# A change to a kernel

A Trainium2 kernel in raw Bass. Each change is traced through the code before it is run; then its result is given, and at the end why.

## The inputs

From the reference program:

~~~python
D_MODEL = 1024
BATCH = 1
SEQ = 1024
DEPTH = 1
DEC_BATCH = 8
DEC_SEQ = 4
PAST_LEN = 256
PAGE_SIZE = 128
N_META = 16
ATT_WIDTH = D_MODEL // 2
POOL_WIDTH = D_MODEL - ATT_WIDTH
N_ATT_HEADS = 4
HEAD_DIM = ATT_WIDTH // N_ATT_HEADS
QK_DIM = HEAD_DIM // 2
ROPE_DIM = QK_DIM // 4
ROPE_THETA = 500000.0
POOL_WINDOWS = (2, 4, 8, 16)
N_POOL_GROUPS = len(POOL_WINDOWS)
POOL_GROUP_DIM = POOL_WIDTH // N_POOL_GROUPS
POOL_STATE = max(POOL_WINDOWS) - 1
IN_WIDTH = 3 * ATT_WIDTH + POOL_WIDTH
N_KEYS = 128
N_EXPERTS = N_KEYS * N_KEYS
PEER_HEADS = 8
PEER_QDIM = 256
PEER_HALF = PEER_QDIM // 2
PEER_TOPK = 16
PEER_BLOCK = 128
Q_BLOCK = 128
EPS = 1e-6
NEG = -1e30
kernel_name = 'hymba_diffattn_pool_peer_step'
_drawn_inputs = setup_inputs
def setup_inputs(seed: int = 0) -> dict:
    key = jax.random.key(seed)
    ks = jax.random.split(key, 26)
    f32 = jnp.float32
    n_pages = PAST_LEN // PAGE_SIZE
    n_pool = (DEC_BATCH * n_pages * 5) // 4
    nrm = lambda k, s, sc: jax.random.normal(k, s, f32) * sc
    gain = lambda k, s: 1.0 + 0.05 * jax.random.normal(k, s, f32)
    perm = jax.random.permutation(ks[5], n_pool)[:DEC_BATCH * n_pages]
    return {
        'x_prompt': nrm(ks[0], (BATCH, SEQ, D_MODEL), 1.0),
        'x_sample': nrm(ks[1], (DEC_BATCH, DEC_SEQ, D_MODEL), 1.0),
        'cache_k': nrm(ks[2], (DEPTH, n_pool, PAGE_SIZE, N_ATT_HEADS, 2 * QK_DIM), 1.0),
        'cache_v': nrm(ks[3], (DEPTH, n_pool, PAGE_SIZE, N_ATT_HEADS, HEAD_DIM), 1.0),
        'state_pool': nrm(ks[4], (DEPTH, DEC_BATCH, POOL_STATE, POOL_WIDTH), 1.0),
        'page_table': perm.reshape(DEC_BATCH, n_pages).astype(jnp.int32),
        'meta_tokens': nrm(ks[6], (N_META, D_MODEL), 1.0),
        'norm1_g': gain(ks[7], (DEPTH, D_MODEL)),
        'w_in': nrm(ks[8], (DEPTH, D_MODEL, IN_WIDTH), D_MODEL ** -0.5),
        'q_norm_g': gain(ks[9], (DEPTH, QK_DIM)),
        'k_norm_g': gain(ks[10], (DEPTH, QK_DIM)),
        'lambda_q1': nrm(ks[11], (DEPTH, QK_DIM), 0.1),
        'lambda_k1': nrm(ks[12], (DEPTH, QK_DIM), 0.1),
        'lambda_q2': nrm(ks[13], (DEPTH, QK_DIM), 0.1),
        'lambda_k2': nrm(ks[14], (DEPTH, QK_DIM), 0.1),
        'subln_g': gain(ks[15], (DEPTH, HEAD_DIM)),
        'w_pool': nrm(ks[16], (DEPTH, N_POOL_GROUPS, POOL_GROUP_DIM, POOL_GROUP_DIM), POOL_GROUP_DIM ** -0.5),
        'b_pool': nrm(ks[17], (DEPTH, N_POOL_GROUPS, POOL_GROUP_DIM), 0.02),
        'pool_scale': gain(ks[18], (DEPTH, POOL_WIDTH)),
        'w_out': nrm(ks[19], (DEPTH, D_MODEL, D_MODEL), D_MODEL ** -0.5),
        'norm2_g': gain(ks[20], (DEPTH, D_MODEL)),
        'w_query': nrm(ks[21], (DEPTH, D_MODEL, PEER_HEADS * PEER_QDIM), D_MODEL ** -0.5),
        'sub_keys': nrm(ks[22], (DEPTH, PEER_HEADS, 2, N_KEYS, PEER_HALF), PEER_HALF ** -0.5),
        'w_u': nrm(ks[23], (DEPTH, N_EXPERTS, D_MODEL), D_MODEL ** -0.5),
        'w_v': nrm(ks[24], (DEPTH, N_EXPERTS, D_MODEL), 0.3),
    }
def setup_inputs(seed=0):
    import zlib
    import numpy as np
    out = dict(_drawn_inputs(seed))
    spreads = {}
    factors = {'b_pool': 3.407}
    for name, (base, spread) in spreads.items():
        noise = np.random.default_rng([zlib.crc32(name.encode()), seed]).standard_normal(out[name].shape)
        drawn = base * np.exp(spread * noise) if base else spread * noise
        out[name] = __import__('jax').numpy.asarray(drawn.astype(out[name].dtype))
    for name, factor in factors.items():
        out[name] = (out[name] * factor).astype(out[name].dtype)
    return out
~~~

## The kernel

This version passes the check below. Parts that the changes do not touch are left out, as marked.

~~~python
import math
from contextlib import ExitStack
import concourse.bass as bass
from concourse import mybir
import numpy as np
F32 = mybir.dt.float32
BF16 = mybir.dt.bfloat16
I32 = mybir.dt.int32
U32 = mybir.dt.uint32
ALU = mybir.AluOpType
ACT = mybir.ActivationFunctionType
AX = mybir.AxisListType
P = 128
D = 1024
DC = D // P
ATT = 512
HEADS = 4
QK = 64
ROPE = QK // 4
HALF = ROPE // 2
INW = 3 * ATT + 512
META = 16
SEQ = 1024
SEQS = 8
NEW = 4
PAST = 256
PAGE = 128
PAGES = PAST // PAGE
TILES = 9
LAST = TILES - 1
TAIL = META + SEQ - LAST * P
ROWS8 = TAIL + SEQS * NEW
KEYS = LAST * P
KTW = KEYS + ROWS8
WINDOWS = (2, 4, 8, 16)
STATE = 15
PH = 8
NK = 128
TOPK = 16
GROUPS = 2 * PH
PICKS = PH * TOPK
NEXP = NK * NK
EPS = 1e-6
NEG = -1e30
LAM_INIT = 0.8 - 0.6 * math.exp(-0.3 * 0)
GRP = 4
SW = PAST + ROWS8
FOLD = 64
ROWSF = FOLD + ROWS8
TOPU = 10
SN, DN = 7, 5
KVBUF = 3
EARLY = 1
QPICKS = 2 * TOPK
SIDE = [*range(2, 42, 3), *range(42, 54, 2)]
SIDE_LAG = 2
def aside(t, k):
    return 0 < t < LAST and k in SIDE
def steps_of(t):
    return PICKS if t < LAST else PICKS // 2
DIAGS = [(t, k) for t in range(TILES) for k in range(steps_of(t)) if not aside(t, k)]
DIAG_AT = {tk: i for i, tk in enumerate(DIAGS)}
def keys_of(t):
    return min(t + 1, LAST) * P
def blocks_of(t):
    return keys_of(t) // P
class Plan:
    def __init__(self, head0=1, headw=8, scores=(0, 1, 4, 5), scale=(5, 9), exp=(5, 9), combine=(11, 12),
                 flip=(11, 13, 13), evac=(13, 15, 15), values=(15, 16, 17, 18), tops=None):
        self.head0, self.headw, self.scores, self.scale, self.exp = head0, headw, scores, scale, exp
        self.combine, self.flip, self.evac, self.values = combine, flip, evac, values
        self.att = head0 + (HEADS - 1) * headw + values[-1] + 2
        self.squares, self.norm = self.att + 2, self.att + 4
        self.flip_att = self.norm
        self.evac_att = self.flip_att + 2
        self.project = self.flip_att + 2
        self.residual = self.project + DC
        self.x1 = self.project + DC + 3
        self.flip_x1 = (self.x1 - 1, self.x1 + 1)
        self.evac_x1 = (self.x1 + 1, self.x1 + 3)
        self.power, self.r2 = self.x1 + 2, self.x1 + 5
        self.route = self.x1 + 2
        last = [self.route + DC // 2 - 1 + DC * q for q in range(4)]
        self.take = tuple(a + 2 for a in last)
        self.top = self.take[0] + 2
        self.tops = PICKS - 3 - self.top if tops is None else tops
        self.gate = self.top + self.tops
        self.sample0, self.samplew = 0, 20
        self.sample_out = self.sample0 + self.samplew * SEQS // GRP
    def head(self, k, at, h):
        return [i for i, a in enumerate(at) if k == self.head0 + self.headw * h + a]
    def projects(self, k):
        u = 2 * (k - self.project)
        return (u, u + 1) if 0 <= u < 2 * DC else ()
    def routes(self, k):
        u = 2 * (k - self.route)
        if 0 <= u < DC:
            return u, u + 1
        u = DC + k - self.route - DC // 2
        return (u,) if DC <= u < 4 * DC else ()
    def choice(self, k):
        return [divmod(i, TOPU) for i in range(4 * TOPU) if k == self.top + i * self.tops // (4 * TOPU)]
def plan_of(t):
    first = Plan(head0=0, headw=4, scores=(0, 0, 0, 0), scale=(0, 0), exp=(0, 0), combine=(2, 2), flip=(2, 2, 2),
                 evac=(2, 2, 2), values=(3, 3, 3, 3), tops=40)
    second = Plan(head0=33, headw=4, scores=(0, 0, 2, 2), scale=(1, 3), exp=(2, 3), combine=(4, 4), flip=(5, 5, 5),
                  evac=(5, 5, 5), values=(6, 6, 6, 6))
    last = Plan(headw=10, scores=(0, 1, 4, 7), scale=(5, 10), exp=(11, 11), combine=(13, 14), flip=(13, 15, 17),
                evac=(15, 17, 19), values=(18, 19, 20, 21))
    return first if t == 0 else second if t == 1 else last if t == LAST else Plan()
PLAN = [plan_of(t) for t in range(TILES)]
RESIDUAL = [16] + [PLAN[t + 1].residual for t in range(1, LAST)] + [16]
class Counter:
    def __init__(self, eng):
        self.eng, self.count = eng, {}
    def __call__(self, sem, more=1):
        self.count[sem] = self.count.get(sem, 0) + more
        return self.count[sem]
    def settle(self):
        for sem, n in self.count.items():
            self.eng.sem_inc(sem, -n)
        self.count = {}
def build(nc, x, xT, g1T, w_in, gqk, cs, mt, mst, state, w_pool, b_poolT, scaleT, wqT, skT, g2T, g2b, lams,
          rows01, w_out, subT, mask, mext, msam, ktc, vc, pages, wuv, iota,
          y_all, k_all, v_all, p_last, state_old):
    with ExitStack() as ctx:
        def sb(name, n, dt=F32):
            return ctx.enter_context(nc.sbuf_tensor(name, [P, n], dt))
        def pb(name, n):
            return ctx.enter_context(nc.psum_tensor(name, [P, n], F32))
        def sem(name):
            return ctx.enter_context(nc.semaphore(name))
        sam_dram = nc.dram_tensor("sam_dram", [P, ATT], F32).ap()
        qp_dram = nc.dram_tensor("qp_dram", [TILES, P, 1024], F32).ap()
        big1 = sb("big1", 16384)
        big2 = sb("big2", 16384)
        KT = sb("KT", HEADS * KTW)
        V = sb("V", TILES * ATT)
        work = sb("work", 4096)
# ... lines 140 to 150 left out
        idx = [sb("idx0", PICKS, I32), sb("idx1", PICKS, I32)]
# ... lines 152 to 155 left out
        iota16 = sb("iota16", TOPK)
# ... lines 157 to 168 left out
        def part(lo, n):
            return big2[:, lo:lo + n]
        hxT = [part(0, 1024), part(1024, 1024)]
        hx = [part(2048, 1024), part(3072, 1024)]
        hqk = [part(4096, 1024), part(5120, 1024)]
        hsq = part(6144, 1024)
        hgqk = part(7168, 1024)
        hp = [part(8192, 512), part(8704, 512)]
        hdT = part(9216, 512)
        hqp = [part(9728, 1024), part(10752, 1024)]
        hmt = [part(11776, 1024), part(12800, 1024)]
        hcs = [part(13824, ROPE), part(13840, ROPE)]
        hwp = part(13856, 512)
        hst = part(14368, 512)
        hmst = part(14880, 512)
        hrope = part(15392, 512)
        hg1 = part(15904, DC)
        e0, e1, aT, x1n = (work[:, a:a + 1024] for a in (0, 1024, 2048, 3072))
        e_first = [work[:, 2560:2688], work[:, 2688:2816]]
        scores = work[:, 0:2048].rearrange("p (g n) -> p g n", g=GROUPS)
        cand = work[:, 0:2048].rearrange("p (h n) -> p h n", h=PH)
        onehot = work[:, 0:2048].rearrange("p (h k j) -> p h k j", h=PH, k=TOPK)
        skT_sb = work[:, 0:2048].rearrange("p (j n) -> p j n", j=GROUPS)
        qT = qpw[:, 0:512].rearrange("p (h n) -> p h n", h=HEADS)
        pyT = qpw[:, 512:1024].rearrange("p (g n) -> p g n", g=HEADS)
        sv = qpw[:, 0:256].rearrange("p (g k) -> p g k", g=GROUPS)
        si = qpw[:, 256:512].bitcast(U32).rearrange("p (g k) -> p g k", g=GROUPS)
        sif = qpw[:, 512:768].rearrange("p (g k) -> p g k", g=GROUPS)
        tv = qpw[:, 768:896].rearrange("p (h k) -> p h k", h=PH)
        tpos = qpw[:, 896:1024].bitcast(U32).rearrange("p (h k) -> p h k", h=PH)
        mask_sb = maskw[:, :].bitcast(BF16)
        posa, posb, pick1, pick2 = (maskw[:, a:a + PICKS] for a in (0, 128, 256, 384))
        ex0, ex1, exT = ext[:, 0:ROWS8], ext[:, ROWS8:2 * ROWS8], ext[:, 2 * ROWS8:]
        QZ = diag[:, 0:P * (1 + HEADS)]
        AZ = slot5[:, 0:P * (1 + 3 * HEADS)]
        PT = slot5[:, P * (1 + 3 * HEADS):2 * D].rearrange("p (k n) -> p k n", k=3)
        Ps = sam[:, 0:SW]
# ... lines 206 to 210 left out
        def col(i, n=1):
            return sm[:, i:i + n]
        ss1, rs1, ss16, rs16 = col(0), col(1), col(4, 16), col(20, 16)
        eps = col(36)
# ... lines 215 to 225 left out
        Y = pb("Y", 1024)
        S0 = pb("S0", 1024)
        S1 = pb("S1", 1024)
        T = pb("T", 512)
        O = pb("O", 512)
        H = S1
# ... lines 232 to 237 left out
        pe_own, act_own, dve_own, pool_own = sem("pe_own"), sem("act_own"), sem("dve_own"), sem("pool_own")
# ... lines 239 to 293 left out
        proj_ready = sem("proj_ready")
        x1_ready, x1_sq = sem("x1_ready"), sem("x1_sq")
        rs2_ready, r2_ready = sem("rs2_ready"), sem("r2_ready")
        route_ready, sc_ready = sem("route_ready"), sem("sc_ready")
        route_free = sem("route_free")
        gexp_in, gexp_out = sem("gexp_in"), sem("gexp_out")
        kv_free = sem("kv_free")
        kv_in = [sem(f"kv_in{i}") for i in range(KVBUF)]
        sam_in = sem("sam_in")
        sam_min, sam_exp, sam_a = sem("sam_min"), sem("sam_exp"), sem("sam_a")
        sam_store, sam_kept = sem("sam_store"), sem("sam_kept")
        add_free, add_in = sem("add_free"), sem("add_in")
        qz_ready, qz_free = sem("qz_ready"), sem("qz_free")
        pt_ready = sem("pt_ready")
        idx_ready = sem("idx_ready")
        row_free = [sem(f"row_free{s}") for s in range(SN)]
        row_landed = [sem(f"row_landed{s}") for s in range(SN)]
        dot_ready = sem("dot_ready")
        diag_ready = sem("diag_ready")
        y_ready = sem("y_ready")
        y_free = sem("y_free")
        y_store = sem("y_store")
        y_stored = sem("y_stored")
        x1n_read = sem("x1n_read")
        gate_ready = sem("gate_ready")
        amp_ready = sem("amp_ready")
        sum_ready = sem("sum_ready")
        block = ctx.enter_context(nc.Block())
        def exp_of(c, t):
            return e_first[c] if t == 0 else [e0, e1][c][:, 0:keys_of(t)]
        def bank_of(c, t):
            return S0[:, 512 * c:512 * c + P] if t == 0 else S0[:, 0:keys_of(t)]
        def tile_rows(t):
            return P if not isinstance(t, int) or t < LAST else ROWS8
        @block.sync
        def _(sp):
            n = Counter(sp)
            def head_load(t, par):
                sp.wait_ge(in_free, n(in_free))
                sp.dma_start(hxT[par], xT[t]).then_inc(xT_in[par], 16)
                sp.dma_start(hx[par], x[t]).then_inc(x_in[par], 16)
                sp.dma_start(hcs[par], cs[t]).then_inc(cs_in[par], 16)
                sp.dma_start(hmt[par], mt[t]).then_inc(mt_in[par], 16)
            def head_store(t, par):
                r = tile_rows(t)
                sp.wait_ge(k_store, n(k_store))
                sp.dma_start(k_all[t][0:r, :], hqk[par][0:r, 512:1024]).then_inc(stored, 16)
                sp.wait_ge(v_store, n(v_store))
                sp.dma_start(v_all[t][0:r, :], V3[0:r, t, :]).then_inc(stored, 16)
                if r < P:
                    sp.dma_start(p_last, hp[par][0:r, :]).then_inc(stored, 16)
                sp.wait_ge(qp_store, n(qp_store, 2))
                sp.dma_start(qp_dram[t], hqp[par]).then_inc(stored, 16)
                sp.wait_ge(stored, n(stored, 64 if r < P else 48))
                sp.sem_inc(qk_free, 1)
            sp.dma_start(hg1, g1T).then_inc(c_pool, 16)
            head_load(0, 0)
            for c in range(DC):
                sp.dma_start(w_in_sb[:, :, c, :], w_in[c].rearrange("p (q n) -> p q n", q=4)).then_inc(c_w_in[c], 16)
                if c == 3:
# ... lines 354 to 361 left out
                    sp.dma_start(g2w[:, :], g2b).then_inc(c_dve, 16)
                    sp.dma_start(iota16[:, :], iota).then_inc(c_dve, 16)
            sp.dma_start(hwp, w_pool).then_inc(c_pe, 16)
            sp.dma_start(hst[0:SEQS * STATE, :], state).then_inc(c_pe, 16)
# ... lines 366 to 384 left out
            def a_load(t):
                sp.wait_ge(a_over, n(a_over))
                sp.dma_start(mask_sb, mask[t]).then_inc(mask_in, 16)
                sp.dma_start(qpw[:, :], qp_dram[t]).then_inc(qp_in, 16)
            def x_load(t):
                sp.wait_ge(x_free, n(x_free))
                sp.dma_start(e1, x[t]).then_inc(x1_in, 16)
# ... lines 392 to 408 left out
            def y_out(t):
                r = tile_rows(t)
                sp.wait_ge(y_store, n(y_store))
                sp.dma_start(y_all[t][0:r, :], (aT if r == P else e0)[0:r, :]).then_inc(stored, 16)
                sp.wait_ge(stored, n(stored, 16))
                sp.sem_inc(y_stored, 1)
# ... lines 415 to 431 left out
        def _(pool):
            n = Counter(pool)
            pool.memset(ident[:, :], 0.0).then_inc(pool_own, 1)
            pool.memset(hp[1], 0.0).then_inc(p0_ready, 1)
            pool.wait_ge(pool_own, n(pool_own))
            pool.affine_select(out=ident[:, :], in_=ident[:, :], compare_op=ALU.not_equal, fill=1.0,
                               base=0, pattern=[[-1, P]], channel_multiplier=1).then_inc(pool_own, 1)
            pool.wait_ge(pool_own, n(pool_own))
            pool.memset(fold_id[:, :], 0.0).then_inc(pool_own, 1)
            pool.wait_ge(pool_own, n(pool_own))
            for base in (0, -FOLD):
                pool.affine_select(out=fold_id[:, :], in_=fold_id[:, :], compare_op=ALU.not_equal, fill=1.0,
                                   base=base, pattern=[[-1, ROWS8]], channel_multiplier=1).then_inc(pool_own, 1)
                pool.wait_ge(pool_own, n(pool_own))
            pool.sem_inc(ident_pe, 1)
            pool.sem_inc(ident_act, 1)
            pool.wait_ge(c_pool, n(c_pool, 16))
            n.settle()
            def head(par):
                pool.wait_ge(xT_in[par], n(xT_in[par], 16))
                v = hxT[par].rearrange("p (c n) -> p c n", c=DC)
                pool.tensor_tensor(v, v, hg1.unsqueeze(2).to_broadcast([P, DC, P]), ALU.mult).then_inc(pool_own, 1)
                pool.wait_ge(pool_own, n(pool_own))
                pool.sem_inc(xg_ready, 1)
            with pool.Fori(0, LAST // 2):
                head(0)
                head(1)
                n.settle()
            head(0)
            pool.sem_inc(head_over, 1)
            n.settle()
            def gather(t, k):
                s = (t * PICKS + k) % SN
                if t < LAST and k % QPICKS == 0:
                    pool.wait_ge(idx_ready, n(idx_ready))
                if t == LAST and k == 0:
                    pool.wait_ge(idx_ready, n(idx_ready, 5))
                pool.wait_ge(row_free[s], n(row_free[s]))
                pool.indirect_dma_start(ring[s], None, wuv,
                                        bass.IndirectOffsetOnAxis(ap=idx[t % 2][:, k:k + 1], axis=0)
                                        ).then_inc(row_landed[s], 16)
            for t in range(TILES):
                for k in range(PICKS if t < LAST else PICKS // 2):
                    gather(t, k)
        @block.tensor
        def _(pe):
            n = Counter(pe)
            def head(par, first=False, last=False):
                pe.wait_ge(xg_ready, n(xg_ready))
                if first:
                    pe.wait_ge(z_free, n(z_free, 4))
                    for c in range(DC):
                        pe.wait_ge(c_w_in[c], n(c_w_in[c], 16))
                        for q in range(4):
                            mm = pe.matmul(zbank[q], hxT[par][:, c * P:(c + 1) * P], w_in_sb[:, q, c, :],
                                           start=(c == 0), stop=(c == DC - 1), skip_group_check=True)
                            if c == DC - 1:
                                mm.then_inc(z_ready, 1)
                else:
                    for q in range(4):
                        pe.wait_ge(z_free, n(z_free))
# ... lines 493 to 537 left out
            def fold(j):
                if j % 4 == 0:
                    pe.wait_ge(wq_in[j // 4], n(wq_in[j // 4], 16))
                pe.wait_ge(fold_free, n(fold_free))
                for c in range(DC):
                    mm = pe.matmul(fold_bank[j % 2][:, c * P:(c + 1) * P], wqT_sb[:, j, c * P:(c + 1) * P],
                                   skT_sb[:, j, :], start=True, stop=True)
                mm.then_inc(fold_ready, 1)
# ... lines 546 to 617 left out
            def sample_flip():
                pe.wait_ge(sam_a, n(sam_a))
                pe.wait_ge(t_free, n(t_free))
                pe.transpose(T[:, 0:P], Ps[:, 0:P], ident[:, :])
                pe.transpose(T[:, P:2 * P], Ps[:, P:2 * P], ident[:, :])
                pe.transpose(T[0:ROWS8, 2 * P:3 * P], Ps[:, 2 * P:SW], ident[:, :]).then_inc(t_ready, 1)
# ... lines 624 to 641 left out
            def flip_att():
                pe.wait_ge(att_ready, n(att_ready))
                pe.wait_ge(t_free, n(t_free))
                for h in range(HEADS):
                    mm = pe.transpose(T[:, h * P:(h + 1) * P], att[:, h * P:(h + 1) * P], ident[:, :])
                mm.then_inc(t_ready, 1)
            def project(u):
                c, m = divmod(u, 2)
                if u == 0:
                    pe.wait_ge(t_evac, n(t_evac))
                    pe.wait_ge(s_free, n(s_free))
                lhs = aT[:, c * P:(c + 1) * P] if c < HEADS else pyT[:, c - HEADS, :]
                mm = pe.matmul(S0[:, m * 512:(m + 1) * 512], lhs, w_out_sb[:, c, m * 512:(m + 1) * 512],
                               start=(c == 0), stop=(c == DC - 1), skip_group_check=True)
                if u == 2 * DC - 1:
                    mm.then_inc(proj_ready, 1)
            def flip_x1(m):
                if m == 0:
                    pe.wait_ge(x1_ready, n(x1_ready))
                pe.wait_ge(t_free, n(t_free))
                for i in range(4):
                    b = 4 * m + i
                    mm = pe.transpose(T[:, i * P:(i + 1) * P], x1n[:, b * P:(b + 1) * P], ident[:, :])
                mm.then_inc(t_ready, 1)
# ... lines 666 to 710 left out
            def g_step(t, k, w, steps):
# ... lines 712 to 714 left out
                if not aside(t, k):
# ... lines 716 to 718 left out
                    for m in range(2):
                        mm = pe.matmul(Y[0:w, m * 512:(m + 1) * 512], diag[:, d * P:d * P + w],
                                       v_ring[s][:, m * 512:(m + 1) * 512],
                                       start=(k == 0), stop=(k == steps - 1), skip_group_check=True)
                    mm.then_inc(row_free[s] if k < steps - 1 else y_ready, 1)
                if k == RESIDUAL[t]:
                    if 0 < t < LAST:
# ... lines 726 to 741 left out
        def _(act):
# ... lines 743 to 789 left out
            def exps(c, t):
                last = t == LAST
                act.wait_ge(nm_ready, n(nm_ready))
                e = exp_of(c, t)
                act.activation(e, e, ACT.Exp, scale=-1.0, bias=nm[:, c:c + 1],
                               accum_out=sums[:, c:c + 1]).then_inc(act_own, 1)
                if last:
                    act.activation([ex0, ex1][c], [ex0, ex1][c], ACT.Exp, scale=-1.0, bias=nm[:, c:c + 1],
                                   accum_out=sums[:, 2 + c:3 + c]).then_inc(act_own, 1)
                act.wait_ge(act_own, n(act_own, 2 if last else 1))
                if c == 0:
                    act.sem_inc(exp_ready, 1)
            def evac(dst, src):
                act.wait_ge(t_ready, n(t_ready))
                act.activation(dst, src, ACT.Copy).then_inc(act_own, 1)
                act.wait_ge(act_own, n(act_own))
                act.sem_inc(t_free, 1)
                act.sem_inc(t_evac, 1)
# ... lines 808 to 898 left out
            def quarter_exp(q):
                ks = slice(2 * TOPK * q, 2 * TOPK * (q + 1))
                act.wait_ge(gexp_in, n(gexp_in))
                act.activation(gate[0][:, ks], gate[0][:, ks], ACT.Exp).then_inc(gexp_out, 1)
            for k in range(PICKS):
                a_part(k, 0)
# ... lines 905 to 914 left out
        def _(dve):
# ... lines 916 to 929 left out
            for i in range(2):
                dve.tensor_tensor_reduce(out=att[:, i * 128:i * 128 + QK], in0=att[:, i * 128:i * 128 + QK],
                                         in1=att[:, i * 128 + QK:(i + 1) * 128], scale=1.0, scalar=0.0,
                                         op0=ALU.mult, op1=ALU.add, accum_out=lamt[:, i:i + 1]).then_inc(dve_own, 1)
                dve.wait_ge(dve_own, n(dve_own))
            dve.sem_inc(lam_ready, 1)
            dve.sem_inc(a_over, 1)
            n.settle()
            def head(par, t):
# ... lines 939 to 942 left out
                qk3 = qk.rearrange("p (g n) -> p g n", g=16)
                dve.tensor_tensor(hsq, qk, qk, ALU.mult).then_inc(dve_own, 1)
                dve.wait_ge(dve_own, n(dve_own))
                dve.tensor_reduce(ss16, hsq.rearrange("p (g n) -> p g n", g=16), AX.X, ALU.add).then_inc(ss16_ready, 1)
                dve.wait_ge(rs16_ready, n(rs16_ready))
                dve.reciprocal(rs16, rs16).then_inc(dve_own, 1)
# ... lines 949 to 951 left out
                dve.wait_ge(dve_own, n(dve_own))
                dve.tensor_tensor(qk, qk, hgqk, ALU.mult).then_inc(dve_own, 1)
                dve.wait_ge(dve_own, n(dve_own))
                dve.wait_ge(cs_in[par], n(cs_in[par], 16))
# ... lines 956 to 959 left out
                for to, u, w in zip(tmp, (a, b, b, a), (cos, sin, cos, sin)):
                    dve.tensor_tensor(to, u, w, ALU.mult).then_inc(dve_own, 1)
                dve.wait_ge(dve_own, n(dve_own, 4))
                dve.tensor_tensor(a, tmp[0], tmp[1], ALU.subtract).then_inc(dve_own, 1)
                dve.tensor_tensor(b, tmp[2], tmp[3], ALU.add).then_inc(dve_own, 1)
                dve.wait_ge(dve_own, n(dve_own, 2))
                dve.sem_inc(qk_ready, 1)
# ... lines 967 to 974 left out
                for g in range(4):
                    dve.tensor_scalar(hqp[par][:, 512 + g * P:512 + (g + 1) * P], pyp[:, g * P:(g + 1) * P],
                                      bpT[:, g:g + 1], scT[:, g:g + 1], ALU.add, ALU.mult).then_inc(dve_own, 1)
                dve.wait_ge(dve_own, n(dve_own, 4))
                dve.sem_inc(py_free, 1)
# ... lines 980 to 990 left out
            dve.wait_ge(dve_own, n(dve_own))
            dve.tensor_scalar(coef[:, 1:2], lamt[:, 0:1], -LAM_INIT, None, ALU.add).then_inc(dve_own, 1)
            dve.wait_ge(dve_own, n(dve_own))
            dve.memset(coef[:, 0:1], 1.0).then_inc(dve_own, 1)
            dve.tensor_copy(coef[:, 2:3], r01[:, 0:1]).then_inc(dve_own, 1)
            dve.tensor_tensor(coef[:, 3:4], coef[:, 1:2], r01[:, 0:1], ALU.mult).then_inc(dve_own, 1)
            dve.scalar_tensor_tensor(scoef, r01[:, 2:3], coef[:, 1:2], r01[:, 1:2], ALU.mult, ALU.add)\
                .then_inc(dve_own, 1)
            dve.wait_ge(dve_own, n(dve_own, 4))
            def fold(j):
                dve.wait_ge(fold_ready, n(fold_ready))
                dve.tensor_tensor(w_route[:, :, j * P:(j + 1) * P],
                                  fold_bank[j % 2][:, :].rearrange("p (c n) -> p c n", c=DC),
                                  g2c.unsqueeze(2).to_broadcast([P, DC, P]), ALU.mult).then_inc(dve_own, 1)
                dve.wait_ge(dve_own, n(dve_own))
                dve.sem_inc(fold_free, 1)
                if j == GROUPS // 2 - 1:
                    dve.sem_inc(folded_lo, 1)
                if j == GROUPS - 1:
                    dve.sem_inc(folded_hi, 1)
            def scale_w_out():
                dve.sem_inc(route_w, 1)
                dve.wait_ge(wo_in, n(wo_in, 16))
                for c in range(HEADS):
                    dve.tensor_scalar(w_out_sb[:, c, :], w_out_sb[:, c, :], subc, 1.0 - LAM_INIT, ALU.mult, ALU.mult)\
                        .then_inc(dve_own, 1)
                dve.wait_ge(dve_own, n(dve_own, HEADS))
                dve.sem_inc(wo_ready, 1)
# ... lines 1019 to 1044 left out
            def combine(part, t):
                last, e0, e1 = t == LAST, exp_of(0, t), exp_of(1, t)
                if part == 0:
                    dve.wait_ge(exp_ready, n(exp_ready))
                    if last:
                        dve.tensor_tensor(sums[:, 0:2], sums[:, 0:2], sums[:, 2:4], ALU.add).then_inc(dve_own, 1)
                        dve.wait_ge(dve_own, n(dve_own))
                    dve.reciprocal(rc, sums[:, 0:2]).then_inc(dve_own, 1)
                    dve.wait_ge(dve_own, n(dve_own))
                    dve.tensor_tensor(rc, rc, coef[:, 2:4] if last else coef[:, 0:2], ALU.mult).then_inc(dve_own, 1)
                    dve.wait_ge(dve_own, n(dve_own))
                    dve.tensor_scalar(e1, e1, rc[:, 1:2], None, ALU.mult).then_inc(dve_own, 1)
                    if last:
                        dve.tensor_scalar(ex1, ex1, rc[:, 1:2], None, ALU.mult).then_inc(dve_own, 1)
                    dve.wait_ge(dve_own, n(dve_own, 2 if last else 1))
                else:
                    dve.scalar_tensor_tensor(e0, e0, rc[:, 0:1], e1, ALU.mult, ALU.add).then_inc(dve_own, 1)
                    if last:
                        dve.scalar_tensor_tensor(ex0, ex0, rc[:, 0:1], ex1, ALU.mult, ALU.add).then_inc(dve_own, 1)
                    dve.wait_ge(dve_own, n(dve_own, 2 if last else 1))
                    dve.sem_inc(a_ready, 1)
            def sample(k, g, s):
# ... lines 1067 to 1083 left out
                if k == s + 8:
                    dve.wait_ge(qz_free, n(qz_free))
                    dve.sem_inc(kv_free, 1)
                    dve.tensor_tensor_reduce(out=Ps, in0=sam_s, in1=msam_sb[g], scale=-(QK ** -0.5), scalar=3e38,
                                             op0=ALU.add, op1=ALU.min, accum_out=snm).then_inc(dve_own, 1)
                    dve.wait_ge(dve_own, n(dve_own))
                    dve.sem_inc(sam_min, 1)
                if k == s + 10:
                    dve.wait_ge(sam_exp, n(sam_exp))
                    dve.reciprocal(src, ssum).then_inc(dve_own, 1)
                    dve.wait_ge(dve_own, n(dve_own))
                    dve.tensor_tensor(src, src, scoef, ALU.mult).then_inc(dve_own, 1)
                    dve.wait_ge(dve_own, n(dve_own))
                    dve.tensor_scalar(Ps, Ps, src, None, ALU.mult).then_inc(sam_a, 1)
                for i in range(GRP):
                    b = GRP * g + i
# ... lines 1100 to 1124 left out
            def sample_out():
                dve.tensor_copy(sam_o, sam_y).then_inc(dve_own, 1)
                dve.wait_ge(dve_own, n(dve_own))
                dve.sem_inc(sam_store, 1)
                dve.sem_inc(y_free, 1)
                for s in range(3, SN - 1):
                    dve.sem_inc(row_free[s], 1)
            def top16(values, indices, source, which, lo):
# ... lines 1133 to 1140 left out
                if lo == 0:
# ... lines 1142 to 1144 left out
                    dve.wait_ge(dve_own, n(dve_own, m))
            def lookup(pick, pos, half, q):
                hs, ks = slice(2 * q, 2 * q + 2), slice(2 * TOPK * q, 2 * TOPK * (q + 1))
                shape = [P, 2, TOPK, TOPK]
                dve.tensor_tensor(onehot[:, hs], pos[:, ks].rearrange("p (h k) -> p h k", h=2).unsqueeze(3)
                                  .to_broadcast(shape),
                                  iota16[:, :].unsqueeze(1).unsqueeze(1).to_broadcast(shape),
                                  ALU.is_equal).then_inc(dve_own, 1)
                dve.wait_ge(dve_own, n(dve_own))
                keys = sif.rearrange("p (h c) k -> p h c k", c=2)[:, hs, half, :]
                dve.tensor_tensor(onehot[:, hs], onehot[:, hs], keys.unsqueeze(2).to_broadcast(shape), ALU.mult)\
                    .then_inc(dve_own, 1)
                dve.wait_ge(dve_own, n(dve_own))
                dve.tensor_reduce(pick[:, ks], work[:, 512 * q:512 * (q + 1)].rearrange("p (m j) -> p m j", j=TOPK),
                                  AX.X, ALU.add).then_inc(dve_own, 1)
                dve.wait_ge(dve_own, n(dve_own))
            def top_part(t, q, u):
                h0, g0 = 2 * q, 4 * q
                ks = slice(2 * TOPK * q, 2 * TOPK * (q + 1))
                if u == 0:
                    dve.wait_ge(sc_ready, n(sc_ready))
                if u < 4:
                    g = g0 + u // 2 * 2
                    top16(sv, si, scores, (g, g + 1), 8 * (u % 2))
                if u == 4:
                    dve.tensor_copy(sif[:, g0:g0 + 4, :], si[:, g0:g0 + 4, :]).then_inc(dve_own, 1)
                    sv4 = sv.rearrange("p (h c) k -> p h c k", c=2)[:, h0:h0 + 2]
                    shape = [P, 2, TOPK, TOPK]
                    dve.tensor_tensor(cand[:, h0:h0 + 2].rearrange("p h (a b) -> p h a b", a=TOPK),
                                      sv4[:, :, 0, :].unsqueeze(3).to_broadcast(shape),
                                      sv4[:, :, 1, :].unsqueeze(2).to_broadcast(shape), ALU.add).then_inc(dve_own, 1)
                    dve.wait_ge(dve_own, n(dve_own, 2))
                if u == 5 or u == 6:
                    top16(tv, tpos, cand, (h0 + u - 5,), 0)
                if u == 7:
                    top16(tv, tpos, cand, (h0, h0 + 1), 8)
                if u == 8:
                    tp = qpw[:, 896:1024].bitcast(U32)[:, ks]
                    tmp = idx[t % 2][:, ks].bitcast(U32)
                    for op, by, to in ((ALU.logical_shift_right, 4, posa), (ALU.bitwise_and, TOPK - 1, posb)):
                        dve.tensor_scalar(tmp, tp, by, None, op).then_inc(dve_own, 1)
                        dve.wait_ge(dve_own, n(dve_own))
                        dve.tensor_copy(to[:, ks], tmp).then_inc(dve_own, 1)
                        dve.wait_ge(dve_own, n(dve_own))
                    lookup(pick1, posa, 0, q)
                if u == 9:
                    lookup(pick2, posb, 1, q)
                    dve.scalar_tensor_tensor(pick1[:, ks], pick1[:, ks], float(NK), pick2[:, ks], ALU.mult, ALU.add)\
                        .then_inc(dve_own, 1)
                    dve.wait_ge(dve_own, n(dve_own))
                    dve.tensor_copy(idx[t % 2][:, ks], pick1[:, ks]).then_inc(dve_own, 1)
                    dve.wait_ge(dve_own, n(dve_own))
                    dve.sem_inc(idx_ready, 1)
                    if t == LAST and q == 3:
                        dve.tensor_copy(idx[t % 2][FOLD:ROWSF, 0:PICKS // 2], idx[t % 2][0:ROWS8, PICKS // 2:])\
                            .then_inc(dve_own, 1)
                        dve.wait_ge(dve_own, n(dve_own))
                        dve.sem_inc(idx_ready, 1)
            def a_part(k, t):
                at, last = PLAN[t], t == LAST
                for h in range(HEADS):
                    for turn in at.head(k, at.scale, h):
                        scale_mask(h, 1 - turn, t)
                        if last and h == HEADS - 1 and turn == 1:
                            dve.sem_inc(add_free, 1)
                    for part in at.head(k, at.combine, h):
                        combine(part, t)
                        if t > 0 and h == HEADS - 1 and part == 1:
                            dve.sem_inc(x_free, 1)
                if t == 0:
# ... lines 1215 to 1218 left out
                if k == at.squares:
                    dve.wait_ge(a_used, n(a_used))
                    dve.wait_ge(att_raw, n(att_raw))
                    if last:
                        dve.wait_ge(add_in, n(add_in, 16))
                        dve.tensor_tensor(att[:, :], att[:, :], add_o, ALU.add).then_inc(dve_own, 1)
                        dve.wait_ge(dve_own, n(dve_own))
                    dve.tensor_tensor(e0[:, 0:ATT], att[:, :], att[:, :], ALU.mult).then_inc(dve_own, 1)
                    dve.wait_ge(dve_own, n(dve_own))
                    dve.tensor_reduce(ss4, e0[:, 0:ATT].rearrange("p (h n) -> p h n", h=HEADS), AX.X, ALU.add)\
# ... lines 1229 to 1236 left out
                if k == at.x1:
                    dve.wait_ge(x1_in, n(x1_in, 16))
                    dve.wait_ge(proj_ready, n(proj_ready))
                    if t > 0:
                        dve.wait_ge(x1n_read, n(x1n_read))
                    dve.tensor_tensor(x1n, e1 if t > 0 else x1n, S0[:, :], ALU.add).then_inc(dve_own, 1)
                    dve.wait_ge(dve_own, n(dve_own))
                    dve.sem_inc(s_free, 1)
# ... lines 1245 to 1251 left out
                if t > 0:
                    for q, u in at.choice(k):
                        top_part(t, q, u)
                if t == 0 and at.top <= k < at.top + TOPU:
                    top_part(0, 0, k - at.top)
                g3 = gate[t % 2][:, :].rearrange("p (h k) -> p h k", h=PH)
                if t > 0 and k == at.gate:
                    dve.tensor_tensor(g3, tv, tv[:, :, 0:1].to_broadcast([P, PH, TOPK]), ALU.subtract)\
                        .then_inc(dve_own, 1)
                    dve.wait_ge(dve_own, n(dve_own))
                    dve.sem_inc(gexp_in, 1)
                if t > 0 and k == at.gate + 2:
                    dve.wait_ge(gexp_out, n(gexp_out))
                    dve.tensor_reduce(gsum, g3, AX.X, ALU.add).then_inc(dve_own, 1)
                    dve.wait_ge(dve_own, n(dve_own))
                    dve.reciprocal(grec, gsum).then_inc(dve_own, 1)
                    dve.wait_ge(dve_own, n(dve_own))
                    dve.tensor_tensor(g3, g3, grec.unsqueeze(2).to_broadcast([P, PH, TOPK]), ALU.mult)\
                        .then_inc(dve_own, 1)
                    dve.wait_ge(dve_own, n(dve_own))
                    dve.sem_inc(gate_ready, 1)
                    dve.sem_inc(a_over, 1)
            def promote(last=False):
                dve.scalar_tensor_tensor(H[:, :], x1n, r2, g2w[:, :], ALU.mult, ALU.mult).then_inc(dve_own, 1)
                dve.wait_ge(dve_own, n(dve_own))
                if last:
                    dve.tensor_copy(H[FOLD:ROWSF, :], H[0:ROWS8, :]).then_inc(dve_own, 1)
                    dve.wait_ge(dve_own, n(dve_own))
            def g_step(t, k):
                use, s = divmod(t * PICKS + k, SN)
                dve.wait_ge(row_landed[s], 16 * (use + 1))
                dot = dve.tensor_tensor_reduce(out=u_ring[s], in0=H[:, :], in1=u_ring[s],
                                               scale=1.0, scalar=0.0, op0=ALU.mult, op1=ALU.add,
                                               accum_out=dots[:, s:s + 1])
                if k < PICKS - 1:
                    dot.then_inc(dot_ready, 1)
                else:
                    dot.then_inc(dve_own, 1)
                    dve.wait_ge(dve_own, n(dve_own))
                    dve.sem_inc(dot_ready, 1)
            def add_row(t, k):
                s = (t * PICKS + k) % SN
                dve.wait_ge(amp_ready, n(amp_ready))
                dve.scalar_tensor_tensor(x1n, v_ring[s], amp[:, s:s + 1], x1n, ALU.mult, ALU.add).then_inc(dve_own, 1)
                dve.wait_ge(dve_own, n(dve_own))
                dve.sem_inc(row_free[s], 1)
                if k == SIDE[-1]:
                    dve.sem_inc(sum_ready, 1)
            def finish(r, last_slot):
                dve.wait_ge(y_ready, n(y_ready))
                dve.sem_inc(row_free[last_slot], 1)
                dve.tensor_copy((aT if r == P else e0)[0:r, :], Y[0:r, :]).then_inc(dve_own, 1)
                dve.wait_ge(dve_own, n(dve_own))
                dve.sem_inc(y_free, 1)
                dve.sem_inc(y_store, 1)
            def quarter_in(q):
                ks, hs = slice(2 * TOPK * q, 2 * TOPK * (q + 1)), slice(2 * q, 2 * q + 2)
                g3 = gate[0][:, ks].rearrange("p (h k) -> p h k", h=2)
                dve.tensor_tensor(g3, tv[:, hs], tv[:, hs, 0:1].to_broadcast([P, 2, TOPK]), ALU.subtract)\
                    .then_inc(dve_own, 1)
                dve.wait_ge(dve_own, n(dve_own))
                dve.sem_inc(gexp_in, 1)
            def quarter_out(q):
                ks, hs = slice(2 * TOPK * q, 2 * TOPK * (q + 1)), slice(2 * q, 2 * q + 2)
                g3 = gate[0][:, ks].rearrange("p (h k) -> p h k", h=2)
                dve.wait_ge(gexp_out, n(gexp_out))
                dve.tensor_reduce(gsum[:, hs], g3, AX.X, ALU.add).then_inc(dve_own, 1)
                dve.wait_ge(dve_own, n(dve_own))
                dve.reciprocal(grec[:, hs], gsum[:, hs]).then_inc(dve_own, 1)
                dve.wait_ge(dve_own, n(dve_own))
                dve.tensor_tensor(g3, g3, grec[:, hs].unsqueeze(2).to_broadcast([P, 2, TOPK]), ALU.mult)\
                    .then_inc(dve_own, 1)
                dve.wait_ge(dve_own, n(dve_own))
                dve.sem_inc(gate_ready, 1)
            def g_rest(t):
                for k in range(EARLY, PICKS):
                    g_step(t, k)
                    if aside(t, k - SIDE_LAG):
                        add_row(t, k - SIDE_LAG)
                    if t == 0 and k - 1 in (TOPU, 2 * TOPU, 3 * TOPU):
                        quarter_out(k // TOPU)
                        if k // TOPU == 3:
                            dve.sem_inc(a_over, 1)
                    if t == 0 and 1 <= k <= 3 * TOPU:
                        q, u = divmod(TOPU + k - 1, TOPU)
                        top_part(0, q, u)
                        if u == TOPU - 1:
                            quarter_in(q)
                    a_part(k, t + 1)
            def turn(t, last):
                promote(last)
                for k in range(EARLY):
                    g_step(t, k)
                finish(P, (t * PICKS - 1) % SN)
            for j in range(GROUPS):
                fold(j)
            for k in range(PICKS):
                a_part(k, 0)
                if k == PLAN[0].norm:
                    scale_w_out()
            quarter_in(0)
# ... lines 1353 to 1364 left out
def rotary_table():
    pos = np.zeros(TILES * P)
    pos[:META + SEQ] = np.arange(META + SEQ)
    pos[META + SEQ:LAST * P + ROWS8] = PAST + np.arange(SEQS * NEW) % NEW
    inv = (np.float32(500000.0) ** (-np.arange(0, ROPE, 2, dtype=np.float32) / ROPE)).astype(np.float32)
    ang = (pos.astype(np.float32)[:, None] * inv[None, :]).astype(np.float64)
    return np.concatenate([np.cos(ang), np.sin(ang)], 1).astype(np.float32).reshape(TILES, P, ROPE)
# ... lines 1372 to 1407 left out
def kernel(x_prompt, x_sample, cache_k, cache_v, state_pool, page_table, meta_tokens, norm1_g, w_in,
# ... lines 1409 to 1419 left out
    def wide(row):
        return np.broadcast_to(row.reshape(1, -1), (P, row.size))
# ... lines 1422 to 1433 left out
    ins = dict(
# ... lines 1435 to 1438 left out
        gqk=np.concatenate([wide(np.tile(a["q_norm_g"], 8)), wide(np.tile(a["k_norm_g"], 8))], 1),
# ... lines 1440 to 1459 left out
    for name, v in ins.items():
        arrays["in_" + name] = v = np.ascontiguousarray(v)
        args.append(nc.dram_tensor("in_" + name, v.shape, mybir.dt.from_np(v.dtype), kind="ExternalInput").ap())
    for name, shape in outs.items():
        args.append(nc.dram_tensor("out_" + name, shape, F32, kind="ExternalOutput").ap())
# ... lines 1465 to 1475 left out
~~~

## The check

Each version is built for the chip and then run in the instruction-level simulator with its race detector on. The run must end, and the outputs must be finite and agree with the reference within bounds. A version can fail by a data race, a semaphore race, a deadlock, NaN or inf, wrong values, a read of memory that it has not written, or a refusal by the build. The simulator fills memory that was never written with NaN and refuses most reads of bytes that still belong to an earlier tile.

## Change 1, to the kernel above

~~~diff
--- before.py
+++ after.py
@@ -64,6 +64,10 @@
     return min(t + 1, LAST) * P
 def blocks_of(t):
     return keys_of(t) // P
+LOOKS, LOOK_LAG = 8, 6
+def by_pool(t, q):
+    return q in (1, 2) if t == 0 else q < 3
+PARTS = [(q, u) for q in range(4) for u in range(TOPU) if u < TOPU - 1 or not by_pool(1, q)]
 class Plan:
     def __init__(self, head0=1, headw=8, scores=(0, 1, 4, 5), scale=(5, 9), exp=(5, 9), combine=(11, 12),
                  flip=(11, 13, 13), evac=(13, 15, 15), values=(15, 16, 17, 18), tops=None):
@@ -99,7 +103,10 @@
         u = DC + k - self.route - DC // 2
         return (u,) if DC <= u < 4 * DC else ()
     def choice(self, k):
-        return [divmod(i, TOPU) for i in range(4 * TOPU) if k == self.top + i * self.tops // (4 * TOPU)]
+        return [PARTS[i] for i in range(len(PARTS)) if k == self.top + i * self.tops // len(PARTS)]
+    def looks(self, k):
+        at = [self.top + PARTS.index((q, TOPU - 2)) * self.tops // len(PARTS) + LOOK_LAG for q in range(3)]
+        return [(q, k - a) for q, a in enumerate(at) if 0 <= k - a < LOOKS]
 def plan_of(t):
     first = Plan(head0=0, headw=4, scores=(0, 0, 0, 0), scale=(0, 0), exp=(0, 0), combine=(2, 2), flip=(2, 2, 2),
                  evac=(2, 2, 2), values=(3, 3, 3, 3), tops=40)
@@ -306,6 +313,7 @@
         qz_ready, qz_free = sem("qz_ready"), sem("qz_free")
         pt_ready = sem("pt_ready")
         idx_ready = sem("idx_ready")
+        pos_ready, picked = sem("pos_ready"), sem("picked")
         row_free = [sem(f"row_free{s}") for s in range(SN)]
         row_landed = [sem(f"row_landed{s}") for s in range(SN)]
         dot_ready = sem("dot_ready")
@@ -462,17 +470,51 @@
             n.settle()
             def gather(t, k):
                 s = (t * PICKS + k) % SN
-                if t < LAST and k % QPICKS == 0:
+                if t < LAST and k % QPICKS == 0 and not by_pool(t, k // QPICKS):
                     pool.wait_ge(idx_ready, n(idx_ready))
                 if t == LAST and k == 0:
-                    pool.wait_ge(idx_ready, n(idx_ready, 5))
+                    pool.wait_ge(idx_ready, n(idx_ready, 2))
                 pool.wait_ge(row_free[s], n(row_free[s]))
                 pool.indirect_dma_start(ring[s], None, wuv,
                                         bass.IndirectOffsetOnAxis(ap=idx[t % 2][:, k:k + 1], axis=0)
                                         ).then_inc(row_landed[s], 16)
+            def look(t, q, u):
+                hs, ks = slice(2 * q, 2 * q + 2), slice(2 * TOPK * q, 2 * TOPK * (q + 1))
+                shape = [P, 2, TOPK, TOPK]
+                half = u // 3
+                if u == 0:
+                    pool.wait_ge(pos_ready, n(pos_ready))
+                if u in (0, 3):
+                    pool.tensor_tensor(onehot[:, hs], [posa, posb][half][:, ks].rearrange("p (h k) -> p h k", h=2)
+                                       .unsqueeze(3).to_broadcast(shape),
+                                       iota16[:, :].unsqueeze(1).unsqueeze(1).to_broadcast(shape),
+                                       ALU.is_equal).then_inc(pool_own, 1)
+                if u in (1, 4):
+                    keys = sif.rearrange("p (h c) k -> p h c k", c=2)[:, hs, half, :]
+                    pool.tensor_tensor(onehot[:, hs], onehot[:, hs], keys.unsqueeze(2).to_broadcast(shape), ALU.mult)\
+                        .then_inc(pool_own, 1)
+                if u in (2, 5):
+                    pool.tensor_reduce([pick1, pick2][half][:, ks],
+                                       work[:, 512 * q:512 * (q + 1)].rearrange("p (m j) -> p m j", j=TOPK),
+                                       AX.X, ALU.add).then_inc(pool_own, 1)
+                if u == 6:
+                    pool.scalar_tensor_tensor(pick1[:, ks], pick1[:, ks], float(NK), pick2[:, ks], ALU.mult, ALU.add)\
+                        .then_inc(pool_own, 1)
+                if u == 7:
+                    pool.tensor_copy(idx[t % 2][:, ks], pick1[:, ks]).then_inc(pool_own, 1)
+                pool.wait_ge(pool_own, n(pool_own))
+                if u == 7:
+                    pool.sem_inc(picked, 1)
             for t in range(TILES):
                 for k in range(PICKS if t < LAST else PICKS // 2):
                     gather(t, k)
+                    for q in (1, 2):
+                        u = k - LOOK_LAG - TOPU * q + 1
+                        if t == 0 and 0 <= u < LOOKS:
+                            look(0, q, u)
+                    if t < LAST:
+                        for q, u in PLAN[t + 1].looks(k):
+                            look(t + 1, q, u)
         @block.tensor
         def _(pe):
             n = Counter(pe)
@@ -1186,8 +1228,11 @@
                         dve.wait_ge(dve_own, n(dve_own))
                         dve.tensor_copy(to[:, ks], tmp).then_inc(dve_own, 1)
                         dve.wait_ge(dve_own, n(dve_own))
-                    lookup(pick1, posa, 0, q)
-                if u == 9:
+                    if by_pool(t, q):
+                        dve.sem_inc(pos_ready, 1)
+                    else:
+                        lookup(pick1, posa, 0, q)
+                if u == 9 and not by_pool(t, q):
                     lookup(pick2, posb, 1, q)
                     dve.scalar_tensor_tensor(pick1[:, ks], pick1[:, ks], float(NK), pick2[:, ks], ALU.mult, ALU.add)\
                         .then_inc(dve_own, 1)
@@ -1196,6 +1241,7 @@
                     dve.wait_ge(dve_own, n(dve_own))
                     dve.sem_inc(idx_ready, 1)
                     if t == LAST and q == 3:
+                        dve.wait_ge(picked, n(picked, 3))
                         dve.tensor_copy(idx[t % 2][FOLD:ROWSF, 0:PICKS // 2], idx[t % 2][0:ROWS8, PICKS // 2:])\
                             .then_inc(dve_own, 1)
                         dve.wait_ge(dve_own, n(dve_own))
@@ -1270,6 +1316,8 @@
                         .then_inc(dve_own, 1)
                     dve.wait_ge(dve_own, n(dve_own))
                     dve.sem_inc(gate_ready, 1)
+                    if t < LAST:
+                        dve.wait_ge(picked, n(picked, 3))
                     dve.sem_inc(a_over, 1)
             def promote(last=False):
                 dve.scalar_tensor_tensor(H[:, :], x1n, r2, g2w[:, :], ALU.mult, ALU.mult).then_inc(dve_own, 1)
@@ -1331,6 +1379,7 @@
                     if t == 0 and k - 1 in (TOPU, 2 * TOPU, 3 * TOPU):
                         quarter_out(k // TOPU)
                         if k // TOPU == 3:
+                            dve.wait_ge(picked, n(picked, 2))
                             dve.sem_inc(a_over, 1)
                     if t == 0 and 1 <= k <= 3 * TOPU:
                         q, u = divmod(TOPU + k - 1, TOPU)
~~~

### Trace

1. Hunks in order.
 - Constants: `LOOKS, LOOK_LAG = 8, 6`, `by_pool` and `PARTS`.
 - `choice` spreads `PARTS` instead of 40 units, and `looks` is new.
 - New semaphores `pos_ready` and `picked`.
 - `gather` drops the `idx_ready` wait for quarters that pool computes, and the LAST wait falls from 5 to 2.
 - `look` puts the index lookup on pool. It touches `onehot` (`work`), `posa`/`posb`/`pick1`/`pick2` (`maskw`), `sif` (`qpw`), `iota16` and `idx`.
 - The pool loop calls `look`.
 - `top_part` u 8 posts `pos_ready`, and u 9 is skipped for pool quarters.
 - `picked` waits come before the fold copy, before `a_over` at the gate, and before `a_over` at tile 0.

2. `PARTS` has 9+9+9+10 = 37 entries. Entry (q,8) is at 8, 17 and 26, and quarter 3 holds 27 to 36 including (3,9). The default plan has att 45, project 51, x1 62, route 64, take (69,77,85,93), top 71, tops 54.
 - DVE reaches (q,8) at 71+11=82, 71+24=95 and 71+37=108.
 - Pool looks begin at 88, 101 and 114 and end at 95, 108 and 121. None overlap, and all are below 128.

3. Other plans. Tile 1 has top 79 and tops 46: (q,8) at 88, 100, 111, looks at 94, 106, 117, ending at 124. LAST has top 80 and tops 45: (q,8) at 89, 100, 111, looks at 95, 106, 117, ending at 124. Every look fits inside its gather loop. Quarter starts stay behind `take`: in tile 1 entries 9, 18, 27 fall at 90, 101, 112 against takes 85, 93, 101.

4. Can pool hang on `pos_ready`? DVE posts it in iteration k; pool waits for it after gather k+6. DVE at k needs rows only up to k, already issued. Tile 0: `divmod(TOPU + k - 1, TOPU)` gives (1,8) at k=9 and (2,8) at k=19; pool's `u = k - LOOK_LAG - TOPU * q + 1` is 0 at 15 and 25. The same lag of 6 applies, so that side closes.

5. Can DVE hang on `picked`? There are three places.
 - Tile 0, k=31: `quarter_out(3)` has already posted `gate_ready`, then DVE waits for 2. Pool posts the second after gather(0,32) and look u=7. That gather needs slot 4, last used by row 25, whose dot was issued six steps earlier and whose gate is quarter 0. It does not need `a_over` or any later signal that DVE is withholding.
 - Gate, k=127 of tiles before LAST: the last look is at 121 or 124, so rows no later than 117 must be free.
 - LAST: entry 36 is at 80 + 1620//37 = 80+43 = 123. Pool posts the third `picked` after gather(7,124), which is later than DVE's own k.

6. The last case deserves a closer look. Gather(7,124) waits for the row 117 slot. Dot 117 was issued six iterations before DVE blocks at 123, and 117 is not in `SIDE`, so PE frees it after ACT's amplitude. DVE is withholding the fold copy, its second `idx_ready`, the gate work at 125 and its own later row steps; none feeds row 117. Pool's next `idx_ready` wait is at tile 8. The ACT and PE step bodies are partly left out, but in the printed order DVE `g_step` 124 needs the same gather directly afterwards. No cycle is visible.

7. `idx_ready` counts. DVE posts in tile 0 for q 0 and 3, in tiles 1 to 7 for q 3 only, and in LAST for q 3 plus the fold: 2+7+2. Pool waits at k=0 and k=96 in tile 0, at k=96 in tiles 1 to 7, then for 2: 2+7+2. Quarters 0 to 2 of tiles 1 to 7, and quarters 1 and 2 of tile 0, need no wait because pool wrote them itself, and each look waits on `pool_own`. In tile 0, quarter 1 is ready at 22 before gather 32, and quarter 2 at 32 before gather 64.

8. `picked` counts: 2 in tile 0, then 3 for each of tiles 1 to 8. DVE waits for 2, 3 at each of seven gates, and 3 at the fold: the gate wait has `if t < LAST`, so LAST is not counted twice. The fold copy reads quarters 2 and 3 and writes quarters 0 and 1 on other partitions; all three pool quarters are finished by then.

9. Does a gather DMA still read `idx[t % 2]` when pool rewrites it? Tile t+1's writes come at k≥95 of tile t. Every one of the seven slots has been waited on through `row_free` since tile t-1's gathers, so those rows landed and were consumed. DVE's `tmp` writes in the same columns complete before `pos_ready`.

10. Can something overwrite `work` under pool? Quarter q of `scores`, `cand` and `onehot` is columns 512q to 512q+511 in all three views, so DVE work on quarter q+1 is disjoint. Pool's first write follows DVE's last `cand` read, as u 8 comes after u 7; the inner waits of `top16` are left out, but u 8 reads the `tpos` result. Tile 1's e0 is 0:256 and e1 is 1024:1280, which hits pool's quarter 2. Tile 1 heads begin at k=33, and DVE has waited for both `picked` at 31. ACT's exps wait on `nm_ready` from DVE. `x_load` into e1 waits for `x_free`, posted only in a combine, also after that wait in DVE order.

11. `maskw` and `qpw` are reloaded by `a_load` on `a_over`, now posted after `picked` in tile 0 and at the gates. In LAST the fold wait at 123 precedes the gate at 125. `sif` is copied and waited for in u 4, before `pos_ready`. `iota16` has its load waited for by DVE, and `pos_ready` carries that order to pool.

12. Pool hazards. Each op is followed by `pool.wait_ge(pool_own, n(pool_own))`, which covers the rule in the Trainium skill's "GPSIMD Engine Reference" that a Pool instruction reading partitions a different core wrote must wait on the producer's semaphore. `n.settle()` after the head brings the count back to zero, so targets start at 1. Each `sem_inc(picked, 1)` follows such a wait.

13. Operand legality. All operands are SBUF, so the PSUM bar is not met. Shapes match DVE's `lookup`: [P,2,16,16], a reduce of [P,32,16] to [P,32], then float to int32 of exact integers below 16384. Are `is_equal`, free-axis `tensor_reduce` and `scalar_tensor_tensor` accepted on pool? The same reference names VectorE for free-axis reduction; for these forms the Trainium skill does not say that a build refuses them. This stays a residual risk of H.

14. Weighing. Counts, lags and buffer reuse all balance, and the closest schedule, the `picked` wait at k=123 against the look at 124, needs only row 117. The riskiest new access is pool's `onehot` in quarter 2 of tile 0 against tile 1's e1, closed by `dve.wait_ge(picked, n(picked, 2))`. The forecast is a pass, with a build refusal of a pool op as the main alternative.

Verdict before the run: it passes the check (chance of passing: 77 in 100).

### Result

The version was refused by the build.

~~~text
AssertionError: tensor_tensor on nc.gpsimd: is_equal with in0 dt.float32, in1 dt.float32 and out dt.float32 has no Pool-engine datapath: with a floating-point out the Pool engine runs only pow, or add, subtract and mult on floating-point inputs (neuron-cc: NCC_IBIR766 "the Pool engine only supports pow/add/subtract/mult for float TensorTensor", or NCC_IXCG966 / NCC_IXCG083 when in0 is a 32- or 64-bit integer); use nc.vector.tensor_tensor
  line 1514, in kernel: build(nc, *args)
  line 439, in build: @block.gpsimd
  line 514, in _: look(0, q, u)
  line 488, in look: pool.tensor_tensor(onehot[:, hs], [posa, posb][half][:, ks].rearrange("p (h k) -> p h k", h=2)
~~~

## Trying a fix

Step 13 of the trace raised this as residual risk H: `is_equal` on pool. The message names the `u in (0, 3)` branch of `look`, where `pool.tensor_tensor` writes float32 `onehot` with `ALU.is_equal`. A float output there allows only `pow`, `add`, `subtract` and `mult`.

~~~diff
--- before.py
+++ after.py
@@ -489,5 +489,7 @@
                                        .unsqueeze(3).to_broadcast(shape),
                                        iota16[:, :].unsqueeze(1).unsqueeze(1).to_broadcast(shape),
-                                       ALU.is_equal).then_inc(pool_own, 1)
+                                       ALU.subtract).then_inc(pool_own, 1)
+                    pool.wait_ge(pool_own, n(pool_own))
+                    pool.tensor_scalar(onehot[:, hs], onehot[:, hs], 0.0, None, ALU.is_equal).then_inc(pool_own, 1)
                 if u in (1, 4):
                     keys = sif.rearrange("p (h c) k -> p h c k", c=2)[:, hs, half, :]
~~~

Position minus `iota16` is an exact small integer, zero only at the match, so comparing it with 0.0 gives the same one-hot values. The added increment of `pool_own` has its own wait, so the counts stay balanced, and the lookup stays on pool. The open risks are refusals that the first one hid: `tensor_scalar` with `is_equal`, the free-axis `tensor_reduce` or `scalar_tensor_tensor` on pool. They keep the forecast near even. Chance of passing: 50 in 100.

The patched version was refused by the build.

~~~text
AssertionError: assertion failed: (engine == EngineType::DVE &&
matches!(axis, AxisListType::X | AxisListType::XY | AxisListType::XYZ |
AxisListType::XYZW)) ||
(engine == EngineType::Pool &&
matches!(axis, AxisListType::C | AxisListType::XYZWC))
  line 1516, in kernel: build(nc, *args)
  line 439, in build: @block.gpsimd
  line 516, in _: look(0, q, u)
  line 499, in look: pool.tensor_reduce([pick1, pick2][half][:, ks],
~~~

### A second try, on top of the first

The first fault is gone: the build passes `tensor_tensor` with subtract and `tensor_scalar` with `is_equal`, and a second fault that the first one hid now shows. The message names `pool.tensor_reduce` in the `u in (2, 5)` branch of `look`. Its assertion accepts axes X to XYZW only on DVE, and on Pool only C or XYZWC. Change 1 carried `AX.X` over from the `lookup` of DVE. The repair has to sum the 16 columns of each one-hot row on pool in an accepted form: three in-place adds over 8, 4 and 2 columns, then a fourth into the pick. The same slip may sit in `u == 6`, whose `scalar_tensor_tensor` the build has not reached on pool. It is mended too, as `tensor_scalar` with mult, then an add.

~~~diff
--- before.py
+++ after.py
@@ -497,10 +497,15 @@
                         .then_inc(pool_own, 1)
                 if u in (2, 5):
-                    pool.tensor_reduce([pick1, pick2][half][:, ks],
-                                       work[:, 512 * q:512 * (q + 1)].rearrange("p (m j) -> p m j", j=TOPK),
-                                       AX.X, ALU.add).then_inc(pool_own, 1)
+                    rows = work[:, 512 * q:512 * (q + 1)].rearrange("p (m j) -> p m j", j=TOPK)
+                    for w in (8, 4, 2):
+                        pool.tensor_tensor(rows[:, :, 0:w], rows[:, :, 0:w], rows[:, :, w:2 * w], ALU.add)\
+                            .then_inc(pool_own, 1)
+                        pool.wait_ge(pool_own, n(pool_own))
+                    pool.tensor_tensor([pick1, pick2][half][:, ks], rows[:, :, 0], rows[:, :, 1], ALU.add)\
+                        .then_inc(pool_own, 1)
                 if u == 6:
-                    pool.scalar_tensor_tensor(pick1[:, ks], pick1[:, ks], float(NK), pick2[:, ks], ALU.mult, ALU.add)\
-                        .then_inc(pool_own, 1)
+                    pool.tensor_scalar(pick1[:, ks], pick1[:, ks], float(NK), None, ALU.mult).then_inc(pool_own, 1)
+                    pool.wait_ge(pool_own, n(pool_own))
+                    pool.tensor_tensor(pick1[:, ks], pick1[:, ks], pick2[:, ks], ALU.add).then_inc(pool_own, 1)
                 if u == 7:
                     pool.tensor_copy(idx[t % 2][:, ks], pick1[:, ks]).then_inc(pool_own, 1)
~~~

Each row holds at most one nonzero, an integer below 128, so the halving sum is exact, and the scaled index stays below 16384. Every new operation has one increment and one wait on `pool_own`. The adds stay in the same `work` quarter, so buffer reuse is unchanged. The remaining risks are a race or deadlock in the handoff that no run has yet tested, and parts of the ACT and DVE code are not printed. A pass is likelier than not. Chance of passing: 73 in 100.

The patched version passed the check.

The run shows that the build takes the four halving adds, that the kernel ends with no race reported and that its values agree with the reference; it was not run on a chip. The patch cures both faults for the check and keeps the lookup on pool, at the price of more pool operations and waits in `look`. Whether `scalar_tensor_tensor` in `u == 6` had to be replaced is not proven, since no run reached it on pool.

## Why change 1 failed

Two rules decide the case, both from the messages of the build: Pool takes no float comparison through its two-tensor operation, and its `tensor_reduce` accepts only the axes C and XYZWC, so not `AX.X`. Before the change `lookup` ran on DVE, so neither rule applied. The first refusal stops the build at tile 0, k=15 with q=1 (15 - 6 - 10 + 1 = 0), before any semaphore or buffer matters.

On a chip. The build refuses this version, so no program exists and nothing reaches a chip.

The trace in hindsight. Step 13 asked the right question, "Are `is_equal`, free-axis `tensor_reduce` and `scalar_tensor_tensor` accepted on pool?", and then left it as "a residual risk of H". The verdict was still a pass at 77. The builds refused the first two as change 1 wrote them, `is_equal` in a float `tensor_tensor` and `tensor_reduce` over `AX.X`, while `is_equal` in `tensor_scalar` was accepted; the third form was never reached on pool.

The printed code offered a warning. In the passing kernel the printed pool lines hold one `tensor_tensor`, an `ALU.mult` on floats, and no reduce. The printed `is_equal` stands in `lookup` on DVE, and `not_equal` on pool is the `compare_op` of `affine_select`, a different instruction. That showed untested forms; the refusals themselves rest on the messages.

The plan arithmetic of steps 2, 3 and 6 and the counts of steps 7 and 8 recount correctly, and the patched version passed with that schedule and those handoffs. Step 14 rightly named a build refusal of a pool op as the main alternative, but gave it less weight than the balance of counts and buffers.

To carry over. When a block moves from `nc.vector` to `nc.gpsimd`, check each instruction together with its ALU operation, dtypes and reduction axis against what Pool accepts, before tracing semaphores. A `tensor_tensor` with float inputs and output there takes pow, add, subtract or mult, and no comparison; a `tensor_reduce` there does not take `AX.X`. After one refusal, check the rest of the block too, since the build stops at the first.
